# A change to a kernel

A Trainium2 kernel in raw Bass. Each change is traced through the code before it is run; then its result is given, and at the end why.

## The inputs

From the reference program:

~~~python
D_MODEL = 4096
BATCH = 1
SEQ = 256
DEPTH = 2
HEAD_DIM = 128
D_MIX = D_MODEL
BRANCH_WIDTH = D_MIX // 4
GLA_HEADS = BRANCH_WIDTH // HEAD_DIM
GLA_DK = HEAD_DIM // 2
GLA_DV = HEAD_DIM
GLA_RANK = 16
GLA_TAU = 16.0
GLA_CHUNK = 64
SWA_HEADS = BRANCH_WIDTH // HEAD_DIM
SWA_KV_HEADS = SWA_HEADS // 4
SWA_GROUP = SWA_HEADS // SWA_KV_HEADS
SWA_WINDOW = 128
DIFF_HEADS = BRANCH_WIDTH // HEAD_DIM
DIFF_DQK = HEAD_DIM // 2
DIFF_DV = HEAD_DIM
Q_BLOCK = 128
LRU_WIDTH = BRANCH_WIDTH
LRU_BLOCKS = BRANCH_WIDTH // HEAD_DIM
LRU_BLOCK_DIM = LRU_WIDTH // LRU_BLOCKS
LRU_C = 8.0
CONV_WIDTH = 4
NORM_EPS = 1e-6
IN_SPLITS = (
    GLA_HEADS * GLA_DK, GLA_HEADS * GLA_DK, GLA_HEADS * GLA_DV, GLA_RANK,
    SWA_HEADS * HEAD_DIM, SWA_KV_HEADS * HEAD_DIM, SWA_KV_HEADS * HEAD_DIM,
    DIFF_HEADS * 2 * DIFF_DQK, DIFF_HEADS * 2 * DIFF_DQK, DIFF_HEADS * DIFF_DV,
    LRU_WIDTH, D_MIX,
)
D_IN = sum(IN_SPLITS)
kernel_name = 'hybrid_parallel_heads_block'
~~~

The reference program's inputs, by name, type and shape:

~~~text
x: float32 [1, 256, 4096]
norm_w: float32 [2, 4096]
w_in: float32 [2, 4096, 11792]
w_out: float32 [2, 4096, 4096]
gla_w_up: float32 [2, 16, 512]
gla_b_up: float32 [2, 512]
gla_norm_w: float32 [2, 128]
swa_q_norm: float32 [2, 128]
swa_k_norm: float32 [2, 128]
swa_sinks: float32 [2, 8]
diff_q_norm: float32 [2, 64]
diff_k_norm: float32 [2, 64]
diff_lq1: float32 [2, 64]
diff_lk1: float32 [2, 64]
diff_lq2: float32 [2, 64]
diff_lk2: float32 [2, 64]
diff_out_norm: float32 [2, 128]
lru_conv_w: float32 [2, 4, 1024]
lru_conv_b: float32 [2, 1024]
lru_w_r: float32 [2, 8, 128, 128]
lru_b_r: float32 [2, 1024]
lru_w_i: float32 [2, 8, 128, 128]
lru_b_i: float32 [2, 1024]
lru_lambda: float32 [2, 1024]
~~~

## The kernel

This version passes the check below. Parts that the changes do not touch are left out, as marked.

~~~python
import math
from contextlib import ExitStack
import concourse.bass as bass
from concourse import mybir
F32 = mybir.dt.float32
F32R = mybir.dt.float32r
ALU = mybir.AluOpType
ACT = mybir.ActivationFunctionType
AX = mybir.AxisListType
P = 128
def hybrid_trunk(nc, x, norm_w, w_in, w_out, gla_w_up, gla_b_up, gla_norm_w,
                 swa_q_norm, swa_k_norm, swa_sinks, diff_q_norm, diff_k_norm,
                 diff_lq1, diff_lk1, diff_lq2, diff_lk2, diff_out_norm,
                 lru_conv_w, lru_conv_b, lru_w_r, lru_b_r, lru_w_i, lru_b_i, lru_lambda, out):
    DEPTH, D, D_IN = w_in.shape
    SEQ = x.shape[1]
    T = SEQ // P
    KT = D // P
    NC = 512
    KG = 2
    NG = KT // KG
    RAW, HI, LO = 4, 4, 4
    RANK = gla_w_up.shape[1]
    AR = 2 * RANK
    BW = D // 4
    DK = 64
    HEADS = BW // P
    GLA_QK = HEADS * DK
    EPS = 1e-6
    TAU = 16.0
    MASKED = 1e30
    assert (T, KT, NG, HEADS, RANK) == (2, 32, 16, 8, 16)
    C_A = 2 * GLA_QK + BW
    C_SWA = C_A + RANK
    C_DIFF = C_SWA + BW + 2 * 2 * P
    C_RX = C_DIFF + 3 * BW
    C_GATE = C_RX + BW
    assert C_GATE + D == D_IN
    J_GQ, J_GK, J_GV, J_SQ, J_RX, J_KV, J_DQ, J_DK, J_DV, J_GATE, J_OUT, CHUNKS = \
        0, 1, 2, (4, 8), (5, 7), 6, 9, 11, 13, 15, 23, 31
    IN_COLS = ([i * NC for i in range(4)] + [C_SWA, C_RX, C_SWA + 2 * NC, C_RX + NC, C_SWA + NC]
               + [C_DIFF + i * NC for i in range(6)] + [C_GATE + i * NC for i in range(8)])
    J_GLA, J_KEYS, J_SWA, J_DIFF = J_GV + 2, J_KV + 1, J_KV + 2, J_GATE + 1
    N_ROWS = 13 + 5 * DEPTH
    DIFF_PE = ({0: "turn", 1: "scores", 5: "wT", 6: "o"}, {7: "turn", 8: "scores", 12: "wT", 13: "o"})
    DIFF_ACT = ({3: "turned", 6: "exp", 9: "out"}, {10: "turned", 12: "exp", 15: "out"})
    DIFF_DVE = ({4: "scores", 6: "w", 7: "wT"}, {11: "scores", 12: "w", 14: "wT"})
    TAIL_SPLIT = {0: 9, 1: 10, 2: 11, 3: 12, 4: 13, 8: 14, 10: 15}
    Q_NORM, Q_LRU, Q_SQ, Q_SK, Q_DQ, Q_DK, Q_LAM, Q_YS, Q_SINK, Q_SLOPE, NQ = \
        0, 32, 104, 105, 106, 107, 108, 112, 144, 152, 160
    ctx = ExitStack()
    with ctx:
        def sb(name, shape, dt=F32):
            return ctx.enter_context(nc.sbuf_tensor(name, shape, dt))
        def sem(name):
            return ctx.enter_context(nc.semaphore(name))
        A = sb("act", [P, KT, 2, SEQ], F32R)
        F = sb("act_T", [P, KT * SEQ])
        YB = sb("mix_Y", [P, T * D])
# ... lines 60 to 62 left out
        stage = sb("stage", [P, T, NC])
        wa = sb("wa", [P, KT, AR], F32R)
# ... lines 65 to 70 left out
        par = sb("par", [P, DEPTH, NQ])
        rstd = sb("rstd", [P, T])
# ... lines 73 to 76 left out
        MIX = sb("mix", [P, 4352])
        Y = YB[:, 0:6 * BW].rearrange("p (t n) -> p t n", t=T)
        x_in_sb = YB[:, :].rearrange("p (t n) -> p t n", t=T)
        rx = YB[:, 6 * BW:].rearrange("p (h n) -> p h n", h=HEADS)
        gq = F[:, 0:1024].rearrange("p (t n) -> p t n", t=T)
        gk = F[:, 1024:2048].rearrange("p (t n) -> p t n", t=T)
        kT_swa = F[:, 2048:2560]
        skv = F[:, 3072:4096].rearrange("p (t n) -> p t n", t=T)
        dk = F[:, 4096:6144].rearrange("p (t n) -> p t n", t=T)
        dv = F[:, 6144:8192].rearrange("p (t n) -> p t n", t=T)
        def cut(base, size):
            return MIX[:, base:base + size]
# ... lines 89 to 101 left out
        wa_raw = cut(3584, KT * RANK).rearrange("p (k n) -> p k n", k=KT)
# ... lines 103 to 124 left out
        main = [ctx.enter_context(nc.psum_tensor(f"main{t}", [P, NC], F32)) for t in range(T)]
        M = [ctx.enter_context(nc.psum_tensor(f"mixer{k}", [P, NC], F32)) for k in range(6)]
        norm_in, rows_in = sem("norm_in"), sem("rows_in")
# ... lines 128 to 131 left out
        w_hi_ready, w_lo_ready, w_used = sem("w_hi_ready"), sem("w_lo_ready"), sem("w_used")
        a_hi, a_lo = sem("act_hi_ready"), sem("act_lo_ready")
        main0_ready, main_free = sem("main0_ready"), sem("main_free")
        wa_landed, wa_hi_ready, wa_lo_ready = sem("wa_landed"), sem("wa_hi_ready"), sem("wa_lo_ready")
        gate_mult, gate_T, gate_F = sem("gate_mult"), sem("gate_turned"), sem("gate_ready")
        gla_zero, diff_zero = sem("gla_zero"), sem("diff_zero")
        rx_out, rx_T, rx_F = sem("rx_out"), sem("rx_turned"), sem("rx_copied")
        a_sum, a_copied, a_ready, a_up = sem("a_summed"), sem("a_copied"), sem("a_ready"), sem("a_up")
        inv_zero, inv_ready = sem("inv_zero"), sem("inv_ready")
        G = {n: sem("gla_" + n) for n in
             "logit e l1 min g sums exps dec qkd kst turned U qkT S AT ATcopied ATmasked o sq ssq ln rstd y".split()}
        S = {n: sem("swa_" + n) for n in
             "sq ssq ln rstd qn turned qT scores s max neg p sink den rden pT pTc o y".split()}
        K = {n: sem("swak_" + n) for n in "ssq ln rstd kn turned kT".split()}
        L = {n: sem("lru_" + n) for n in
             "w_landed c0 c1 c2 xc gates r i t a ln1 d ix sf u h".split()}
        DF = {n: sem("diff_" + n) for n in
# ... lines 149 to 154 left out
        rs_sum, rs_ln, rs_ready = sem("rs_sum"), sem("rs_ln"), sem("rs_ready")
        block = ctx.enter_context(nc.Block())
        X_PIECES = ((0, NC // 2), (NC // 2, NC // 2)) + tuple((i * NC, NC) for i in range(1, 8))
        def piece_of(q):
            return q if q < 2 else q // 2 + 1
        def group(layer, j, g):
            return (layer * CHUNKS + j) * NG + g
        def evacuated(layer, j):
            return (layer * CHUNKS + j + 1) * T
        def split_at(layer, stage_of, g):
            return (layer * 2 + stage_of) * NG + g + 1
        LAST = DEPTH - 1
        @block.sync
        def _(sp):
            def weights(layer, j, g):
                n = group(layer, j, g)
                rows = slice(g * KG * P, (g + 1) * KG * P)
                if j < J_OUT:
                    src = w_in[layer, rows, IN_COLS[j]:IN_COLS[j] + NC]
                else:
                    src = w_out[layer, rows, (j - J_OUT) * NC:(j - J_OUT + 1) * NC]
                if n >= RAW:
                    sp.wait_ge(w_lo_ready, n - RAW + 1)
                sp.dma_start(w_raw[:, n % RAW, :, :], src.rearrange("(k p) n -> p k n", p=P)
                             ).then_inc(w_landed[n % RAW], 16)
            def x_piece(i):
                base, size = X_PIECES[i]
                cols = slice(base, base + size)
                sp.dma_start(x_in_sb[:, :, cols], x[0, :, cols].rearrange("(t p) n -> p t n", p=P)
                             ).then_inc(x_in[i], 16)
# ... lines 185 to 201 left out
            for t in range(T):
                sp.wait_ge(x_added, DEPTH * 8 * T - T + t + 1)
                sp.dma_start(out[0, t * P:(t + 1) * P, D - NC:D], x_new[:, t, :]).then_inc(end_stored, 16)
            sp.wait_ge(end_stored, 16 * T)
            sp.wait_ge(x_stored, 16 * (DEPTH * 8 - 1))
        @block.gpsimd
        def _(pool):
            pool.memset(ident[:, :], 0.0).then_inc(consts, 1)
            pool.wait_ge(consts, 1)
            pool.affine_select(out=ident[:, :], in_=ident[:, :], compare_op=ALU.not_equal, fill=1.0,
                               base=0, pattern=[[-1, P]], channel_multiplier=1).then_inc(consts, 1)
            def rows(dst, src):
                pool.dma_start(dst, src).then_inc(rows_in, 16)
            r1, r2 = MIX[:, 0:128], MIX[0:76, 128:256]
            rows(r1[64:128, :], lru_conv_w.rearrange("l w (n p) -> (l w n) p", p=P))
            for q, src in enumerate((lru_conv_b, lru_b_r, lru_b_i, lru_lambda)):
                rows(r2[16 * q:16 * q + 16, :], src.rearrange("l (n p) -> (l n) p", p=P))
            for q, src in enumerate((gla_norm_w, swa_q_norm, swa_k_norm, diff_out_norm)):
                rows(r2[64 + 2 * q:66 + 2 * q, :], src)
            for q, src in enumerate((diff_q_norm, diff_k_norm)):
                for c in range(2):
                    rows(r2[72 + 2 * q:74 + 2 * q, c * DK:(c + 1) * DK], src)
            pool.memset(par[:, :, Q_LAM + 1:Q_YS], 0.0)
            for h in range(HEADS):
                pool.memset(par[:, :, Q_SLOPE + h:Q_SLOPE + h + 1], -2.0 ** -(h + 1.0)).then_inc(consts, 1)
            for l in range(DEPTH):
                rows(par[:, l, Q_SINK:Q_SINK + HEADS], swa_sinks[l, :].partition_broadcast(P))
                for q, src in enumerate((diff_lq1, diff_lk1, diff_lq2, diff_lk2)):
                    rows(cut(512 + (4 * l + q) * DK, DK), src[l, :].partition_broadcast(P))
            pool.memset(tri[:, :], 1.0 / TAU).then_inc(consts, 1)
            pool.memset(suf[:, :], 1.0 / TAU).then_inc(consts, 1)
            pool.memset(chunk1[:, :], 0.0).then_inc(consts, 1)
            pool.iota(dist[:, 0:P], pattern=[[-1, P]], base=0, channel_multiplier=1,
                      allow_small_or_imprecise_dtypes=True).then_inc(consts, 1)
            pool.iota(dist[:, P:3 * P], pattern=[[-1, 2 * P]], base=P, channel_multiplier=1,
                      allow_small_or_imprecise_dtypes=True).then_inc(consts, 1)
            pool.wait_ge(consts, 7 + HEADS)
            pool.affine_select(out=tri[:, :], in_=tri[:, :], compare_op=ALU.is_ge, fill=0.0,
                               base=0, pattern=[[1, P]], channel_multiplier=-1).then_inc(consts, 1)
# ... lines 241 to 244 left out
            pool.affine_select(out=dist[:, P:3 * P], in_=dist[:, P:3 * P], compare_op=ALU.is_ge,
                               fill=MASKED, base=P, pattern=[[-1, 2 * P]],
                               channel_multiplier=1).then_inc(consts, 1)
            pool.wait_ge(consts, 11 + HEADS)
            pool.memset(tri[0:DK, DK:P], 0.0).then_inc(consts, 1)
            pool.memset(suf[DK:P, 0:DK], 0.0).then_inc(consts, 1)
            for c in range(2):
                pool.memset(chunk1[c * DK:(c + 1) * DK, c:c + 1], 1.0 / TAU).then_inc(consts, 1)
            def load_rank(layer):
                for q in range(2):
                    pool.dma_start(g_wup[q * RANK:(q + 1) * RANK, :], gla_w_up[layer, :, :]).then_inc(a_up, 16)
                pool.dma_start(g_wup[AR:AR + 1, :], gla_b_up[layer:layer + 1, :]).then_inc(a_up, 16)
                pool.dma_start(wa_raw, w_in[layer, :, C_A:C_A + RANK].rearrange(
                    "(k p) n -> p k n", p=P)).then_inc(wa_landed, 16)
            def mask_intra(layer, i):
                u = layer * 4 + i
                AT = g_AT.rearrange("p (u i) -> p u i", u=4)
                pool.wait_ge(G["ATcopied"], u + 1)
                pool.affine_select(out=AT, in_=AT, compare_op=ALU.is_ge, fill=0.0, base=0,
                                   pattern=[[0, 4], [1, P]], channel_multiplier=-1).then_inc(G["ATmasked"], 1)
                pool.wait_ge(G["ATmasked"], u * 2 + 1)
                pool.memset(AT[0:DK, :, DK:P], 0.0).then_inc(G["ATmasked"], 1)
            def load_x(layer, i):
                f = layer * 8 + i
                if i == 0:
                    pool.wait_ge(DF["y"], layer * 8 + 8)
                elif f:
                    pool.wait_ge(x_added, f * T)
                src = x if layer == 0 else out
                if layer:
                    pool.wait_ge(x_stored, ((layer - 1) * 8 + i + 1) * 16)
                pool.dma_start(x_old, src[0, :, i * NC:(i + 1) * NC].rearrange("(t p) n -> p t n", p=P)
                               ).then_inc(x_loaded, 16)
            def store_x(layer, i):
                pool.wait_ge(x_added, (layer * 8 + i + 1) * T)
                pool.dma_start(out[0, :, i * NC:(i + 1) * NC].rearrange("(t p) n -> p t n", p=P), x_new
                               ).then_inc(x_stored, 16)
            load_rank(0)
            for layer in range(DEPTH):
                for i in range(4):
                    mask_intra(layer, i)
# ... lines 286 to 292 left out
        def _(act):
            def split_hi(layer, stage_of, g):
                if stage_of:
                    act.wait_ge(gate_F, layer * 16 + g + 1)
                    act.wait_ge(w_used, group(layer, J_OUT - 1, g) + 1)
                else:
                    act.wait_ge(x_F, (layer - 1) * 16 + g + 1)
                    act.wait_ge(w_used, group(layer - 1, CHUNKS - 1, g) + 1)
                base = Q_YS if stage_of else Q_NORM
                for k in range(KG * g, KG * g + KG):
                    ins = act.activation(A[:, k, 0, :], F[:, k * SEQ:(k + 1) * SEQ], ACT.Copy,
                                         scale=par[:, layer, base + k:base + k + 1])
                ins.then_inc(a_hi, 1)
            def split_input_hi(q):
                act.wait_ge(x_T, q + 1)
                for k in range(KG):
                    kt = KG * q + k
                    ins = act.activation(A[:, kt, 0, :], M[2 + q % 4][:, k * SEQ:(k + 1) * SEQ], ACT.Copy,
                                         scale=par[:, 0, Q_NORM + kt:Q_NORM + kt + 1])
                ins.then_inc(a_hi, 1)
            def hi(layer, j, g):
                n = group(layer, j, g)
                act.wait_ge(w_landed[n % RAW], 16 * (n // RAW + 1))
                if n >= HI:
                    act.wait_ge(w_used, n - HI + 1)
                act.activation(w_hi[:, n % HI, :, :], w_raw[:, n % RAW, :, :],
                               ACT.Copy).then_inc(w_hi_ready, 1)
            def evacuate(layer, j, dst, func):
                n = layer * CHUNKS + j
                act.wait_ge(main0_ready, n + 1)
                act.activation(dst[:, 0, :], main[0][:, :], func, scale=rstd[:, 0:1]).then_inc(main_free, 1)
                act.wait_ge(w_used, n * NG + NG)
                act.activation(dst[:, 1, :], main[1][:, :], func, scale=rstd[:, 1:2]).then_inc(main_free, 1)
            def rsqrt(dst, src, n, ln, done, u):
                act.activation(dst, src, ACT.Ln, scale=1.0 / n, bias=eps[:, :]).then_inc(ln, 1)
                act.wait_ge(ln, u)
                act.activation(dst, dst, ACT.Exp, scale=-0.5).then_inc(done, 1)
            def gla(u, g):
                if g == 4:
# ... lines 332 to 336 left out
                    act.wait_ge(G["e"], u * 2 + 1)
                    act.activation(g_e, g_e, ACT.Exp, scale=-1.0).then_inc(G["e"], 1)
                    act.wait_ge(G["e"], u * 2 + 2)
                    act.activation(g_l1, g_e, ACT.Ln, bias=one[:, :]).then_inc(G["l1"], 1)
# ... lines 341 to 348 left out
                if g == 10:
                    act.wait_ge(G["turned"], u + 1)
                    act.activation(g_q0[0:DK, :], M[3][0:DK, 0:256], ACT.Copy)
                    act.activation(g_q1[DK:P, :], M[3][DK:P, 0:256], ACT.Copy)
                    act.activation(g_kT, M[3][:, 256:512], ACT.Copy).then_inc(G["qkT"], 1)
                if g == 15:
                    act.wait_ge(G["o"], u + 1)
# ... lines 356 to 358 left out
            def swa_keys(layer, g):
                if g == 7:
                    act.wait_ge(K["ssq"], layer + 1)
                    rsqrt(s_sm[:, 4:8], s_sm[:, 0:4], P, K["ln"], K["rstd"], layer + 1)
                if g == 13:
                    act.wait_ge(K["turned"], layer + 1)
                    act.activation(kT_swa, M[2][:, :], ACT.Copy, scale=par[:, layer, Q_SK:Q_SK + 1]).then_inc(K["kT"], 1)
# ... lines 366 to 383 left out
                def p(q):
                    return par[:, layer, Q_LRU + 8 * q + i:Q_LRU + 8 * q + i + 1]
# ... lines 386 to 440 left out
            def gate_out(layer, i, g, hooks=(8, 10)):
                if g in hooks and i < 6:
                    half = hooks.index(g)
                    act.wait_ge(gate_T, layer * 16 + i * 2 + half + 1)
                    base = i * 1024 + half * 512
                    act.activation(F[:, base:base + 512], M[5][:, :], ACT.Copy).then_inc(gate_F, 1)
            def copy_rx(layer, i, half, bank):
                act.wait_ge(rx_T, layer * 4 + i * 2 + half + 1)
                h = 4 * i + 2 * half
                act.activation(rx[:, h:h + 2, :], M[bank][:, :].rearrange("p (h n) -> p h n", h=2),
                               ACT.Copy).then_inc(rx_F, 1)
            def square_x(layer, i):
                f = layer * 8 + i
                act.wait_ge(x_added, (f + 1) * T)
                for t in range(T):
                    act.activation(x_sq, x_new[:, t, :], ACT.Square,
                                   accum_out=ssq[:, t, i:i + 1]).then_inc(x_sq_act, 1)
                    act.wait_ge(x_sq_act, 8 + f * T + t + 1)
            def copy_x(layer, i, half):
                f = layer * 8 + i
                act.wait_ge(x_T, NG + f * 2 + half + 1)
                base = i * 1024 + half * 512
                act.activation(F[:, base:base + 512], M[half][:, :], ACT.Copy).then_inc(x_F, 1)
            def first_chunk(g):
                if g < NG - 1:
                    split_input_hi(g + 1)
                if 4 <= g < 12:
                    i = g - 4
                    if i == 0:
                        act.wait_ge(x_in[0], 16)
                    act.wait_ge(x_in[i + 1], 16)
                    if i:
                        act.wait_ge(x_sq_act, i)
                    act.activation(stage[:, 1, :], x_in_sb[:, 1, i * NC:(i + 1) * NC], ACT.Square,
                                   accum_out=ssq[:, 1, i:i + 1]).then_inc(x_sq_act, 1)
                if g == 12:
                    act.wait_ge(wa_landed, 16)
                    act.activation(wa[:, :, 0:RANK], wa_raw, ACT.Copy).then_inc(wa_hi_ready, 1)
                if g == 14:
                    act.wait_ge(rs_sum, 1)
                    rsqrt(rstd[:, :], small[:, 30:32], D, rs_ln, rs_ready, 1)
            def next_chunk(layer, g):
                if g < 5:
                    split_hi(layer, 0, g + 9)
                if g == 5:
                    square_x(layer - 1, 7)
                if g == 7:
                    act.wait_ge(wa_landed, layer * 16 + 16)
                    act.activation(wa[:, :, 0:RANK], wa_raw, ACT.Copy).then_inc(wa_hi_ready, 1)
                if g in (8, 9):
                    copy_x(layer - 1, 7, g - 8)
                if g in (10, 11):
                    split_hi(layer, 0, g + 4)
                if g == 12:
                    act.wait_ge(rs_sum, layer + 1)
                    rsqrt(rstd[:, :], small[:, 30:32], D, rs_ln, rs_ready, layer + 1)
            def project(layer, j, g):
                if g != 1 or not 1 <= j <= J_OUT:
                    return
                done = j - 1
                if done == J_GQ:
                    evacuate(layer, done, gq, ACT.Copy)
                elif done == J_GK:
                    evacuate(layer, done, gk, ACT.Copy)
                elif done < J_GV + 2:
                    base = (done - J_GV) * NC
                    evacuate(layer, done, Y[:, :, base:base + NC], ACT.Copy)
                elif done in J_SQ:
                    base = J_SQ.index(done) * NC + BW
                    evacuate(layer, done, Y[:, :, base:base + NC], ACT.Copy)
                elif done in J_RX:
                    i = J_RX.index(done)
                    if i:
                        act.wait_ge(rx_T, layer * 4 + 2)
                    elif layer:
                        act.wait_ge(gate_T, layer * 16)
                    evacuate(layer, done, stage, ACT.Copy)
                    act.wait_ge(main_free, (layer * CHUNKS + done) * T + T)
                    act.sem_inc(rx_out, 1)
                elif done == J_KV:
                    evacuate(layer, done, skv, ACT.Copy)
                elif done < J_DK:
                    base = (done - J_DQ) * NC + 2 * BW
                    evacuate(layer, done, Y[:, :, base:base + NC], ACT.Copy)
                elif done < J_DV:
                    base = (done - J_DK) * NC
                    evacuate(layer, done, dk[:, :, base:base + NC], ACT.Copy)
                elif done < J_GATE:
                    base = (done - J_DV) * NC
                    evacuate(layer, done, dv[:, :, base:base + NC], ACT.Copy)
                else:
                    if done > J_GATE:
                        act.wait_ge(gate_T, layer * 16 + (done - J_GATE) * 2)
                    else:
                        act.wait_ge(rx_T, layer * 4 + 4)
                    evacuate(layer, done, stage, ACT.Silu)
                    act.preload_act_table_set("natural_log_exp_and_others")
            act.dma_start(MIX[0:64, 0:128], norm_w.rearrange("l (k p) -> (l k) p", p=P)).then_inc(norm_in, 16)
            act.preload_act_table_set("natural_log_exp_and_others")
            act.wait_ge(norm_ready, 1)
            split_input_hi(0)
            for layer in range(DEPTH):
                for j in range(CHUNKS):
                    for g in range(NG):
                        hi(layer, j, g)
                        project(layer, j, g)
                        if j == 0 and layer == 0:
                            first_chunk(g)
                        if j == 0 and layer:
                            next_chunk(layer, g)
                        if j == 1 and layer == 0 and g in (7, 9):
                            act.wait_ge(par_exp_in, 1 if g == 7 else 2)
                            if g == 7:
                                act.activation(small[:, 0:4], small[:, 0:4], ACT.Exp).then_inc(par_exp, 1)
                            else:
                                act.activation(cut(1600, 16), cut(1600, 16), ACT.Exp, scale=-1.0).then_inc(par_exp, 1)
                        if j == 1 and g == 3:
                            act.wait_ge(a_sum, layer + 1)
                            act.activation(g_aT, M[1][0:AR + 1, 0:256], ACT.Copy).then_inc(a_copied, 1)
                        if J_GLA <= j < J_GLA + 4:
                            gla(layer * 4 + j - J_GLA, g)
# ... lines 562 to 593 left out
        def _(dve):
            def split_lo(layer, stage_of, g):
                dve.wait_ge(a_hi, split_at(layer, stage_of, g))
                base = Q_YS if stage_of else Q_NORM
                for k in range(KG * g, KG * g + KG):
                    ins = dve.scalar_tensor_tensor(
                        out=A[:, k, 1, :], in0=F[:, k * SEQ:(k + 1) * SEQ], scalar=par[:, layer, base + k:base + k + 1],
                        in1=A[:, k, 0, :].bitcast(F32), op0=ALU.mult, op1=ALU.subtract)
                ins.then_inc(a_lo, 1)
            def split_input_lo(q):
                dve.wait_ge(a_hi, q + 1)
                for k in range(KG):
                    kt = KG * q + k
                    ins = dve.scalar_tensor_tensor(
                        out=A[:, kt, 1, :], in0=M[2 + q % 4][:, k * SEQ:(k + 1) * SEQ],
                        scalar=par[:, 0, Q_NORM + kt:Q_NORM + kt + 1],
                        in1=A[:, kt, 0, :].bitcast(F32), op0=ALU.mult, op1=ALU.subtract)
                ins.then_inc(a_lo, 1)
            def lo(layer, j, g):
                n = group(layer, j, g)
                dve.wait_ge(w_hi_ready, n + 1)
                if n >= LO:
                    dve.wait_ge(w_used, n - LO + 1)
                dve.tensor_tensor(w_lo[:, n % LO, :, :], w_raw[:, n % RAW, :, :],
                                  w_hi[:, n % HI, :, :].bitcast(F32), ALU.subtract).then_inc(w_lo_ready, 1)
            def v3(a):
                return a.rearrange("p (t n) -> p t n", t=T)
# ... lines 621 to 736 left out
                def p(q):
                    return par[:, layer, Q_LRU + 8 * q + i:Q_LRU + 8 * q + i + 1]
# ... lines 739 to 757 left out
            def gate_mult_h(layer, i, g, hooks=(7, 9)):
                if g in hooks and i >= 6:
                    half = hooks.index(g)
                    dve.wait_ge(gate_T, layer * 16 + i * 2 + half + 1)
                    base = i * 1024 + half * 512
                    h = 4 * (i - 6) + 2 * half
                    dve.tensor_tensor(F[:, base:base + 512].rearrange("p (h n) -> p h n", h=2),
                                      M[5][:, :].rearrange("p (h n) -> p h n", h=2), rx[:, h:h + 2, :],
                                      ALU.mult).then_inc(gate_F, 1)
# ... lines 767 to 819 left out
            def gate_mult_y(layer, i):
                dve.wait_ge(main_free, evacuated(layer, J_GATE + i))
                dve.tensor_tensor(stage[:, :, :], stage[:, :, :], Y[:, :, i * NC:(i + 1) * NC],
                                  ALU.mult).then_inc(gate_mult, 1)
            def add_x(layer, i):
                f = layer * 8 + i
                n = layer * CHUNKS + i + J_OUT
                dve.wait_ge(x_loaded, f * 16 + 16)
                if f:
                    dve.wait_ge(x_stored, f * 16)
                if layer < LAST and i:
                    dve.wait_ge(x_F, f * 2)
                for t in range(T):
                    if t == 0:
                        dve.wait_ge(main0_ready, n + 1)
                    else:
                        dve.wait_ge(w_used, n * NG + NG)
                    dve.tensor_tensor(x_new[:, t, :], x_old[:, t, :], main[t][:, :], ALU.add).then_inc(main_free, 1)
                    dve.wait_ge(main_free, n * T + t + 1)
                    dve.sem_inc(x_added, 1)
            def x_rms(layer):
                dve.wait_ge(x_sq_act, 8 + layer * 16)
                if layer == 0:
                    dve.wait_ge(x_sq_dve, 8)
                dve.tensor_reduce(small[:, 30:32], ssq[:, :, :], AX.X, ALU.add).then_inc(rs_sum, 1)
            def invert_rms(layer):
                dve.memset(inv_rms[:, :, :], 0.0).then_inc(inv_zero, 1)
                dve.wait_ge(rs_ready, layer + 1)
                dve.wait_ge(inv_zero, layer + 1)
                dve.reciprocal(inv_rms[:, :, AR:AR + 1], rstd[:, :].unsqueeze(2)).then_inc(inv_ready, 1)
            def rank_lo(layer):
                dve.wait_ge(wa_hi_ready, layer + 1)
                dve.tensor_tensor(wa[:, :, RANK:AR], wa_raw, wa[:, :, 0:RANK].bitcast(F32),
                                  ALU.subtract).then_inc(wa_lo_ready, 1)
            def first_chunk(g):
                if g < NG - 1:
                    split_input_lo(g + 1)
                if 4 <= g < 12:
                    i = g - 4
                    if i == 0:
                        dve.wait_ge(x_in[0], 16)
                    dve.wait_ge(x_in[i + 1], 16)
                    if i:
                        dve.wait_ge(x_sq_dve, i)
                    xp = x_in_sb[:, 0, i * NC:(i + 1) * NC]
                    dve.tensor_tensor_reduce(stage[:, 0, :], xp, xp, 1.0, 0.0, ALU.mult, ALU.add,
                                             ssq[:, 0, i:i + 1]).then_inc(x_sq_dve, 1)
                if g == 13:
                    x_rms(0)
                if g == 14:
                    rank_lo(0)
                if g == 15:
                    invert_rms(0)
            def next_chunk(layer, g):
                if g < 5:
                    split_lo(layer, 0, g + 9)
                if g == 1:
                    add_x(layer - 1, 7)
                if g == 8:
                    rank_lo(layer)
                if g in (10, 11):
                    split_lo(layer, 0, g + 4)
                if g == 9:
                    x_rms(layer)
                if g == 13:
                    invert_rms(layer)
            chain = [0]
            def link(ins):
                chain[0] += 1
                ins.then_inc(par_chain, 1)
                dve.wait_ge(par_chain, chain[0])
            e, s, s2, a = cut(1600, 16), cut(1616, 16), cut(1632, 16), cut(1648, 16)
            lam = cut(1584, 16)
            def parameters(g):
                m1 = M[3]
                if g == 2:
                    dve.wait_ge(rows_in, N_ROWS * 16)
                    lq = cut(512, 512).rearrange("p (l q n) -> p l q n", l=2, q=4)
                    for l in range(DEPTH):
# ... lines 899 to 955 left out
                if g == 15:
                    dve.wait_ge(consts, 15 + HEADS)
                    link(dve.tensor_scalar(dist_swa[:, :], dist[:, :], float(P), MASKED, ALU.is_ge, ALU.mult))
                    link(dve.tensor_tensor(dist_swa[:, :], dist_swa[:, :], dist[:, :], ALU.max))
# ... lines 960 to 962 left out
            dve.wait_ge(norm_turned, 1)
            dve.tensor_copy(par[:, :, Q_NORM:Q_NORM + KT], M[0][:, 0:64].rearrange("p (l k) -> p l k", l=2)
                            ).then_inc(norm_ready, 1)
            dve.wait_ge(norm_ready, 1)
            split_input_lo(0)
            for layer in range(DEPTH):
                for j in range(CHUNKS):
                    for g in range(NG):
                        lo(layer, j, g)
                        if j == 0 and layer == 0:
                            first_chunk(g)
                        if j == 0 and layer:
                            next_chunk(layer, g)
                        if j == 1 and layer == 0:
                            parameters(g)
                        if j == 1 and g == 4:
                            dve.wait_ge(a_copied, layer + 1)
                            dve.tensor_tensor(g_aT[0:AR, :], g_aT[0:AR, :], M[1][0:AR, 256:512], ALU.add).then_inc(a_ready, 1)
                        if j == J_GLA - 1 and g == 8:
# ... lines 982 to 1021 left out
        def _(pe):
            def mm(out_, lhsT, rhs, start, stop):
                return pe.matmul(out_, lhsT, rhs, start=start, stop=stop, skip_group_check=True)
# ... lines 1025 to 1039 left out
            def turn_input(q):
                if q < 2 or q % 2 == 0:
                    pe.wait_ge(x_in[piece_of(q)], 16)
                if q >= 4:
                    pe.wait_ge(a_lo, q - 3)
                for k in range(KG):
                    for t in range(T):
                        c = KG * q + k
                        ins = pe.transpose(M[2 + q % 4][:, (2 * k + t) * P:(2 * k + t + 1) * P],
                                           x_in_sb[:, t, c * P:(c + 1) * P], ident[:, :])
                ins.then_inc(x_T, 1)
            def turn_x(layer, i, half):
                f = layer * 8 + i
                pe.wait_ge(x_added, (f + 1) * T)
                if f:
                    pe.wait_ge(x_F, f * 2 - 1 + half)
                for k in range(2):
                    for t in range(T):
                        c = 2 * half + k
                        ins = pe.transpose(M[half][:, (2 * k + t) * P:(2 * k + t + 1) * P],
                                           x_new[:, t, c * P:(c + 1) * P], ident[:, :])
                ins.then_inc(x_T, 1)
            def rank(layer):
                pe.wait_ge(inv_ready, layer + 1)
                if layer:
                    pe.wait_ge(x_F, layer * 16)
                for t in range(T):
                    mm(M[1][0:AR + 1, t * P:(t + 1) * P], inv_rms[:, t, :], ident[:, :], t == 0, True)
                pe.wait_ge(wa_lo_ready, layer + 1)
                for k in range(KT):
                    if k == 0:
                        for q in range(2):
                            mm(M[1][0:AR, q * SEQ:(q + 1) * SEQ], wa[:, k, :], A[:, k, q, :], False, False)
                    else:
                        ins = mm(M[1][0:AR, :], wa[:, k, :], A[:, k, :, :].rearrange("p q n -> p (q n)"),
                                 False, k == KT - 1)
                ins.then_inc(a_sum, 1)
            def turn_rx(layer, i, half, bank):
                pe.wait_ge(rx_out, layer * 2 + i + 1)
                if i == 0:
                    pe.wait_ge(G["S"], (layer * 4 + J_RX[0] + 1 - J_GLA) * 3 + 3)
                else:
                    pe.wait_ge(rx_F, layer * 4 + 2 + half)
                for k in range(2):
                    for t in range(T):
                        c = 2 * half + k
                        ins = pe.transpose(M[bank][:, (2 * k + t) * P:(2 * k + t + 1) * P],
                                           stage[:, t, c * P:(c + 1) * P], ident[:, :])
                ins.then_inc(rx_T, 1)
# ... lines 1089 to 1173 left out
            def lru(layer, i, g):
                u = layer * 8 + i
                if g == 6:
                    pe.wait_ge(L["xc"], u + 1)
                    pe.wait_ge(L["w_landed"], u * 32 + 32)
                    if u:
                        pe.wait_ge(L["i"], u)
                    mm(M[5][:, 0:256], l_w[:, 0, :], l_xc, True, True)
                    mm(M[5][:, 256:512], l_w[:, 1, :], l_xc, False, True).then_inc(L["gates"], 1)
            def diff(layer, head, s):
# ... lines 1184 to 1203 left out
                if s == "o":
# ... lines 1205 to 1209 left out
                    mm(M[4][:, P:2 * P], d_wT[:, P:2 * P], dv[:, 0, hcol:hcol + P], False, False)
                    mm(M[4][:, P:2 * P], d_wT[:, 2 * P:3 * P], dv[:, 1, hcol:hcol + P], False, True).then_inc(DF["o"], 1)
            def turn_gated(layer, i, g):
                hooks = (4, 7) if i < 6 else (3, 6)
                if g in hooks:
# ... lines 1215 to 1217 left out
                    else:
                        pe.wait_ge(main_free, evacuated(layer, J_GATE + i))
                    if layer * 16 + i * 2 + half:
                        pe.wait_ge(gate_F, layer * 16 + i * 2 + half)
                    for k in range(2):
                        for t in range(T):
                            c = 2 * half + k
                            ins = pe.transpose(M[5][:, (2 * k + t) * P:(2 * k + t + 1) * P],
                                               stage[:, t, c * P:(c + 1) * P], ident[:, :])
                    ins.then_inc(gate_T, 1)
            pe.wait_ge(consts, 2)
            pe.wait_ge(norm_in, 16)
            pe.transpose(M[0][:, 0:64], MIX[0:64, 0:P], ident[0:64, 0:64]).then_inc(norm_turned, 1)
            for q in range(2):
                turn_input(q)
            for layer in range(DEPTH):
                for j in range(CHUNKS):
                    for g in range(NG):
                        n = group(layer, j, g)
                        pe.wait_ge(w_lo_ready, n + 1)
                        if j in (0, J_OUT):
                            pe.wait_ge(a_lo, split_at(layer, j == J_OUT, g))
                        chunk_group(layer, j, g).then_inc(w_used, 1)
                        if j == 0 and layer == 0 and g + 2 < NG:
                            turn_input(g + 2)
                        if j == 0 and layer and g in (4, 5):
                            turn_x(layer - 1, 7, g - 4)
                        if j == 0 and g == NG - 1:
                            rank(layer)
                        if j == 1 and layer == 0 and g == 0:
                            pe.wait_ge(rows_in, N_ROWS * 16)
                            pe.transpose(M[2][:, 0:P], MIX[:, 0:P], ident[:, :])
                            pe.transpose(M[3][:, 0:76], MIX[0:76, P:2 * P], ident[0:76, 0:76]).then_inc(par_turned, 1)
                        if J_GLA <= j < J_GLA + 4:
                            gla(layer, j - J_GLA, g)
# ... lines 1253 to 1273 left out
_INS = ['x', 'norm_w', 'w_in', 'w_out', 'gla_w_up', 'gla_b_up', 'gla_norm_w', 'swa_q_norm', 'swa_k_norm',
        'swa_sinks', 'diff_q_norm', 'diff_k_norm', 'diff_lq1', 'diff_lk1', 'diff_lq2', 'diff_lk2',
        'diff_out_norm', 'lru_conv_w', 'lru_conv_b', 'lru_w_r', 'lru_b_r', 'lru_w_i', 'lru_b_i', 'lru_lambda']
def kernel(**inputs):
# ... lines 1278 to 1283 left out
    for name in _INS:
        a = _np.ascontiguousarray(inputs[name])
        arrays[f"in_{name}"] = a
        args.append(nc.dram_tensor(f"in_{name}", a.shape, _mybir.dt.from_np(a.dtype), kind="ExternalInput").ap())
    shape = inputs['x'].shape
    args.append(nc.dram_tensor("out", shape, _mybir.dt.from_np(_np.dtype('float32')), kind="ExternalOutput").ap())
# ... lines 1290 to 1293 left out
~~~

## The check

Each version is built for the chip and then run in the instruction-level simulator with its race detector on. The run must end, and the outputs must be finite and agree with the reference within bounds. A version can fail by a data race, a semaphore race, a deadlock, NaN or inf, wrong values, a read of memory that it has not written, or a refusal by the build. The simulator fills memory that was never written with NaN and refuses most reads of bytes that still belong to an earlier tile.

## Change 1, to the kernel above

~~~diff
--- before.py
+++ after.py
@@ -40,6 +40,7 @@
         0, 1, 2, (4, 8), (5, 7), 6, 9, 11, 13, 15, 23, 31
     IN_COLS = ([i * NC for i in range(4)] + [C_SWA, C_RX, C_SWA + 2 * NC, C_RX + NC, C_SWA + NC]
                + [C_DIFF + i * NC for i in range(6)] + [C_GATE + i * NC for i in range(8)])
+    J_RANK = J_GV
     J_GLA, J_KEYS, J_SWA, J_DIFF = J_GV + 2, J_KV + 1, J_KV + 2, J_GATE + 1
     N_ROWS = 13 + 5 * DEPTH
     DIFF_PE = ({0: "turn", 1: "scores", 5: "wT", 6: "o"}, {7: "turn", 8: "scores", 12: "wT", 13: "o"})
@@ -210,24 +211,9 @@
             pool.wait_ge(consts, 1)
             pool.affine_select(out=ident[:, :], in_=ident[:, :], compare_op=ALU.not_equal, fill=1.0,
                                base=0, pattern=[[-1, P]], channel_multiplier=1).then_inc(consts, 1)
-            def rows(dst, src):
-                pool.dma_start(dst, src).then_inc(rows_in, 16)
-            r1, r2 = MIX[:, 0:128], MIX[0:76, 128:256]
-            rows(r1[64:128, :], lru_conv_w.rearrange("l w (n p) -> (l w n) p", p=P))
-            for q, src in enumerate((lru_conv_b, lru_b_r, lru_b_i, lru_lambda)):
-                rows(r2[16 * q:16 * q + 16, :], src.rearrange("l (n p) -> (l n) p", p=P))
-            for q, src in enumerate((gla_norm_w, swa_q_norm, swa_k_norm, diff_out_norm)):
-                rows(r2[64 + 2 * q:66 + 2 * q, :], src)
-            for q, src in enumerate((diff_q_norm, diff_k_norm)):
-                for c in range(2):
-                    rows(r2[72 + 2 * q:74 + 2 * q, c * DK:(c + 1) * DK], src)
             pool.memset(par[:, :, Q_LAM + 1:Q_YS], 0.0)
             for h in range(HEADS):
                 pool.memset(par[:, :, Q_SLOPE + h:Q_SLOPE + h + 1], -2.0 ** -(h + 1.0)).then_inc(consts, 1)
-            for l in range(DEPTH):
-                rows(par[:, l, Q_SINK:Q_SINK + HEADS], swa_sinks[l, :].partition_broadcast(P))
-                for q, src in enumerate((diff_lq1, diff_lk1, diff_lq2, diff_lk2)):
-                    rows(cut(512 + (4 * l + q) * DK, DK), src[l, :].partition_broadcast(P))
             pool.memset(tri[:, :], 1.0 / TAU).then_inc(consts, 1)
             pool.memset(suf[:, :], 1.0 / TAU).then_inc(consts, 1)
             pool.memset(chunk1[:, :], 0.0).then_inc(consts, 1)
@@ -279,6 +265,22 @@
                 pool.wait_ge(x_added, (layer * 8 + i + 1) * T)
                 pool.dma_start(out[0, :, i * NC:(i + 1) * NC].rearrange("(t p) n -> p t n", p=P), x_new
                                ).then_inc(x_stored, 16)
+            pool.wait_ge(w_used, 6)
+            def rows(dst, src):
+                pool.dma_start(dst, src).then_inc(rows_in, 16)
+            r1, r2 = MIX[:, 0:128], MIX[0:76, 128:256]
+            rows(r1[64:128, :], lru_conv_w.rearrange("l w (n p) -> (l w n) p", p=P))
+            for q, src in enumerate((lru_conv_b, lru_b_r, lru_b_i, lru_lambda)):
+                rows(r2[16 * q:16 * q + 16, :], src.rearrange("l (n p) -> (l n) p", p=P))
+            for q, src in enumerate((gla_norm_w, swa_q_norm, swa_k_norm, diff_out_norm)):
+                rows(r2[64 + 2 * q:66 + 2 * q, :], src)
+            for q, src in enumerate((diff_q_norm, diff_k_norm)):
+                for c in range(2):
+                    rows(r2[72 + 2 * q:74 + 2 * q, c * DK:(c + 1) * DK], src)
+            for l in range(DEPTH):
+                rows(par[:, l, Q_SINK:Q_SINK + HEADS], swa_sinks[l, :].partition_broadcast(P))
+                for q, src in enumerate((diff_lq1, diff_lk1, diff_lq2, diff_lk2)):
+                    rows(cut(512 + (4 * l + q) * DK, DK), src[l, :].partition_broadcast(P))
             load_rank(0)
             for layer in range(DEPTH):
                 for i in range(4):
@@ -317,12 +319,13 @@
                     act.wait_ge(w_used, n - HI + 1)
                 act.activation(w_hi[:, n % HI, :, :], w_raw[:, n % RAW, :, :],
                                ACT.Copy).then_inc(w_hi_ready, 1)
-            def evacuate(layer, j, dst, func):
+            def evacuate(layer, j, t, dst, func):
                 n = layer * CHUNKS + j
-                act.wait_ge(main0_ready, n + 1)
-                act.activation(dst[:, 0, :], main[0][:, :], func, scale=rstd[:, 0:1]).then_inc(main_free, 1)
-                act.wait_ge(w_used, n * NG + NG)
-                act.activation(dst[:, 1, :], main[1][:, :], func, scale=rstd[:, 1:2]).then_inc(main_free, 1)
+                if t == 0:
+                    act.wait_ge(main0_ready, n + 1)
+                else:
+                    act.wait_ge(w_used, n * NG + NG)
+                act.activation(dst[:, t, :], main[t][:, :], func, scale=rstd[:, t:t + 1]).then_inc(main_free, 1)
             def rsqrt(dst, src, n, ln, done, u):
                 act.activation(dst, src, ACT.Ln, scale=1.0 / n, bias=eps[:, :]).then_inc(ln, 1)
                 act.wait_ge(ln, u)
@@ -473,9 +476,6 @@
                         act.wait_ge(x_sq_act, i)
                     act.activation(stage[:, 1, :], x_in_sb[:, 1, i * NC:(i + 1) * NC], ACT.Square,
                                    accum_out=ssq[:, 1, i:i + 1]).then_inc(x_sq_act, 1)
-                if g == 12:
-                    act.wait_ge(wa_landed, 16)
-                    act.activation(wa[:, :, 0:RANK], wa_raw, ACT.Copy).then_inc(wa_hi_ready, 1)
                 if g == 14:
                     act.wait_ge(rs_sum, 1)
                     rsqrt(rstd[:, :], small[:, 30:32], D, rs_ln, rs_ready, 1)
@@ -484,9 +484,6 @@
                     split_hi(layer, 0, g + 9)
                 if g == 5:
                     square_x(layer - 1, 7)
-                if g == 7:
-                    act.wait_ge(wa_landed, layer * 16 + 16)
-                    act.activation(wa[:, :, 0:RANK], wa_raw, ACT.Copy).then_inc(wa_hi_ready, 1)
                 if g in (8, 9):
                     copy_x(layer - 1, 7, g - 8)
                 if g in (10, 11):
@@ -494,56 +491,65 @@
                 if g == 12:
                     act.wait_ge(rs_sum, layer + 1)
                     rsqrt(rstd[:, :], small[:, 30:32], D, rs_ln, rs_ready, layer + 1)
-            def project(layer, j, g):
-                if g != 1 or not 1 <= j <= J_OUT:
-                    return
+            def project(layer, j, t):
                 done = j - 1
                 if done == J_GQ:
-                    evacuate(layer, done, gq, ACT.Copy)
+                    if t == 0:
+                        act.wait_ge(rs_ready, layer + 1)
+                    evacuate(layer, done, t, gq, ACT.Copy)
                 elif done == J_GK:
-                    evacuate(layer, done, gk, ACT.Copy)
+                    evacuate(layer, done, t, gk, ACT.Copy)
                 elif done < J_GV + 2:
                     base = (done - J_GV) * NC
-                    evacuate(layer, done, Y[:, :, base:base + NC], ACT.Copy)
+                    evacuate(layer, done, t, Y[:, :, base:base + NC], ACT.Copy)
                 elif done in J_SQ:
                     base = J_SQ.index(done) * NC + BW
-                    evacuate(layer, done, Y[:, :, base:base + NC], ACT.Copy)
+                    evacuate(layer, done, t, Y[:, :, base:base + NC], ACT.Copy)
                 elif done in J_RX:
                     i = J_RX.index(done)
-                    if i:
+                    if t == 0 and i:
                         act.wait_ge(rx_T, layer * 4 + 2)
-                    elif layer:
+                    elif t == 0 and layer:
                         act.wait_ge(gate_T, layer * 16)
-                    evacuate(layer, done, stage, ACT.Copy)
-                    act.wait_ge(main_free, (layer * CHUNKS + done) * T + T)
-                    act.sem_inc(rx_out, 1)
+                    evacuate(layer, done, t, stage, ACT.Copy)
+                    if t:
+                        act.wait_ge(main_free, evacuated(layer, done))
+                        act.sem_inc(rx_out, 1)
                 elif done == J_KV:
-                    evacuate(layer, done, skv, ACT.Copy)
+                    evacuate(layer, done, t, skv, ACT.Copy)
                 elif done < J_DK:
                     base = (done - J_DQ) * NC + 2 * BW
-                    evacuate(layer, done, Y[:, :, base:base + NC], ACT.Copy)
+                    evacuate(layer, done, t, Y[:, :, base:base + NC], ACT.Copy)
                 elif done < J_DV:
                     base = (done - J_DK) * NC
-                    evacuate(layer, done, dk[:, :, base:base + NC], ACT.Copy)
+                    evacuate(layer, done, t, dk[:, :, base:base + NC], ACT.Copy)
                 elif done < J_GATE:
                     base = (done - J_DV) * NC
-                    evacuate(layer, done, dv[:, :, base:base + NC], ACT.Copy)
+                    evacuate(layer, done, t, dv[:, :, base:base + NC], ACT.Copy)
                 else:
-                    if done > J_GATE:
-                        act.wait_ge(gate_T, layer * 16 + (done - J_GATE) * 2)
-                    else:
-                        act.wait_ge(rx_T, layer * 4 + 4)
-                    evacuate(layer, done, stage, ACT.Silu)
-                    act.preload_act_table_set("natural_log_exp_and_others")
+                    if t == 0:
+                        act.preload_act_table_set("silu_and_others")
+                        if done > J_GATE:
+                            act.wait_ge(gate_T, layer * 16 + (done - J_GATE) * 2)
+                        else:
+                            act.wait_ge(rx_T, layer * 4 + 4)
+                    evacuate(layer, done, t, stage, ACT.Silu)
+                    if t:
+                        act.preload_act_table_set("natural_log_exp_and_others")
             act.dma_start(MIX[0:64, 0:128], norm_w.rearrange("l (k p) -> (l k) p", p=P)).then_inc(norm_in, 16)
             act.preload_act_table_set("natural_log_exp_and_others")
+            hi(0, 0, 0)
             act.wait_ge(norm_ready, 1)
             split_input_hi(0)
             for layer in range(DEPTH):
                 for j in range(CHUNKS):
                     for g in range(NG):
-                        hi(layer, j, g)
-                        project(layer, j, g)
+                        if layer or j:
+                            hi(layer, j, g)
+                        elif g < NG - 1:
+                            hi(0, 0, g + 1)
+                        if 1 <= j <= J_OUT and g < T:
+                            project(layer, j, g)
                         if j == 0 and layer == 0:
                             first_chunk(g)
                         if j == 0 and layer:
@@ -554,7 +560,10 @@
                                 act.activation(small[:, 0:4], small[:, 0:4], ACT.Exp).then_inc(par_exp, 1)
                             else:
                                 act.activation(cut(1600, 16), cut(1600, 16), ACT.Exp, scale=-1.0).then_inc(par_exp, 1)
-                        if j == 1 and g == 3:
+                        if j == J_RANK - 1 and g == 12:
+                            act.wait_ge(wa_landed, layer * 16 + 16)
+                            act.activation(wa[:, :, 0:RANK], wa_raw, ACT.Copy).then_inc(wa_hi_ready, 1)
+                        if j == J_RANK + 1 and g == 3:
                             act.wait_ge(a_sum, layer + 1)
                             act.activation(g_aT, M[1][0:AR + 1, 0:256], ACT.Copy).then_inc(a_copied, 1)
                         if J_GLA <= j < J_GLA + 4:
@@ -866,8 +875,6 @@
                                              ssq[:, 0, i:i + 1]).then_inc(x_sq_dve, 1)
                 if g == 13:
                     x_rms(0)
-                if g == 14:
-                    rank_lo(0)
                 if g == 15:
                     invert_rms(0)
             def next_chunk(layer, g):
@@ -875,8 +882,6 @@
                     split_lo(layer, 0, g + 9)
                 if g == 1:
                     add_x(layer - 1, 7)
-                if g == 8:
-                    rank_lo(layer)
                 if g in (10, 11):
                     split_lo(layer, 0, g + 4)
                 if g == 9:
@@ -963,19 +968,25 @@
             dve.wait_ge(norm_turned, 1)
             dve.tensor_copy(par[:, :, Q_NORM:Q_NORM + KT], M[0][:, 0:64].rearrange("p (l k) -> p l k", l=2)
                             ).then_inc(norm_ready, 1)
+            lo(0, 0, 0)
             dve.wait_ge(norm_ready, 1)
             split_input_lo(0)
             for layer in range(DEPTH):
                 for j in range(CHUNKS):
                     for g in range(NG):
-                        lo(layer, j, g)
+                        if layer or j:
+                            lo(layer, j, g)
+                        elif g < NG - 1:
+                            lo(0, 0, g + 1)
                         if j == 0 and layer == 0:
                             first_chunk(g)
                         if j == 0 and layer:
                             next_chunk(layer, g)
                         if j == 1 and layer == 0:
                             parameters(g)
-                        if j == 1 and g == 4:
+                        if j == J_RANK - 1 and g == 14:
+                            rank_lo(layer)
+                        if j == J_RANK + 1 and g == 4:
                             dve.wait_ge(a_copied, layer + 1)
                             dve.tensor_tensor(g_aT[0:AR, :], g_aT[0:AR, :], M[1][0:AR, 256:512], ALU.add).then_inc(a_ready, 1)
                         if j == J_GLA - 1 and g == 8:
@@ -1242,7 +1253,7 @@
                             turn_input(g + 2)
                         if j == 0 and layer and g in (4, 5):
                             turn_x(layer - 1, 7, g - 4)
-                        if j == 0 and g == NG - 1:
+                        if j == J_RANK and g == NG - 1:
                             rank(layer)
                         if j == 1 and layer == 0 and g == 0:
                             pe.wait_ge(rows_in, N_ROWS * 16)
~~~

### Trace

1. Hunks in order:
- `J_RANK = J_GV`, which is 2.
- Pool: the `rows` DMAs (into MIX, `par` sinks; `rows_in`) move below the constants, behind `pool.wait_ge(w_used, 6)`, ahead of `load_rank(0)`.
- ACT `evacuate` takes `t`; main[t], `main0_ready`, `w_used`, `main_free`.
- ACT `first_chunk`/`next_chunk` lose the copy of `wa_raw` into `wa`; it goes to j=1, g=12.
- ACT `project` runs at g=0 (t=0) and g=1 (t=1); new `rs_ready` wait; new preload of `silu_and_others`.
- ACT and DVE: `hi`/`lo` run one group ahead in chunk 0 of layer 0.
- The `g_aT` copy moves to j=3, g=3.
- DVE: `rank_lo` moves to j=1, g=14; the `g_aT` add to j=3, g=4.
- PE: `rank` moves to j=2, g=15.

2. Pool rows. Could Pool wait on something that needs rows? `w_used` reaches 6 when PE finishes group 5 of chunk 0. That needs `consts` >= 2 (the identity, issued before the wait), `norm_in`, x pieces, weights and splits with the norm columns of `par`. None reads a row DMA. The first printed reader is PE at j=1, g=0, `pe.wait_ge(rows_in, N_ROWS * 16)`. The count is 1+4+4+4 = 13, plus 5 per layer for two layers: 23, equal to `13 + 5 * DEPTH`. Only the full total is waited for, so out-of-order DMA completion does no harm.

3. Bytes of those DMAs. `r1[64:128]` is partitions 64 to 127; the norm DMA fills partitions 0 to 63 of the same columns, read by the early transpose of `MIX[0:64, 0:P]`. `r2` is columns 128 to 255, the lambda vectors columns 512 to 1023, `wa_raw` 3584 to 4095. These are disjoint. In `par`, sinks are columns 144 to 151, the Pool memset covers 109 to 111, slopes 152 to 159, norms 0 to 31. The moved block carried no `consts` increment: 2+8+3+2 = 15 still meets `pool.wait_ge(consts, 7 + HEADS)`.

4. `hi`/`lo` lookahead. Before the loop n=0; at g=0 n=1; at g=14 n=15; at g=15 none; j=1, g=0 gives n=16. Each n is issued once, in order. Does the lookahead starve PE? At g=7, n=8 waits `w_used` >= 5, i.e. group 4 done, which needs `a_lo` >= 5. Activation split 4 was issued at g=3 on ACT and DVE, so it precedes. At g=14, n=15 needs `w_used` 12, i.e. group 11 and split 11, issued at g=10. DVE's early `lo(0, 0, 0)` follows the copy that increments `norm_ready`, while ACT's `hi(0, 0, 0)` waits only on `w_landed`; no circle. SP refills n only after `w_lo_ready` n-3, so slot reuse still follows both readers.

5. `turn_input` with the lookahead: `turn_input(q)` waits `a_lo` q-3 before reusing M[2+q%4], and `split_input_hi(g+1)` needs `x_T` g+2, made after PE group g-1. PE group g-1 needs `w_lo_ready` g; weight group g-1 is earlier in every queue. Satisfiable.

6. Evacuation. At j, g=0, ACT waits `main0_ready` for chunk j-1 after `hi(layer, j, 0)`. Every `hi` of chunk j-1 is already issued, so PE group 15 of j-1 has its weights as far as ACT is concerned. At g=1, `hi` n=16j+1 needs `w_used` 16j-2, then t=1 waits 16j. The `main_free` increments remain t=0 then t=1, so `evacuated` and the `rx_out` wait, `(n+1)*T`, keep their meaning. `chunk_group` and several mixer hooks are left out, so a hidden hook before (j-1, 15) needing ACT's (j, 0) hook cannot be ruled out from print; the printed DIFF tables do not place an ACT hook at 0.

7. `rstd` before its first evacuation: ACT's own Exp at j=0, g=14 (layer 1: g=12) increments `rs_ready`, and `act.wait_ge(rs_ready, layer + 1)` now stands before the t=0 read. That is the semaphore needed for a same-engine result used as `scale`: the Trainium skill's VectorE page reports a stale read of exactly this kind without one.

8. Earlier write of destinations. Layer 1, `gq` half 0 writes F[0:512] at j=1, g=0. Do the splits still read F? `main0_ready` for chunk 0 follows group 15, which waited `a_lo` for split 15, so all F readers are done. For `stage`: gate chunk 16 (t=0 at j=17) waits `gate_T` layer*16+2, both transposes of the earlier gate; the first gate waits `rx_T` layer*4+4; rx i=1 waits `rx_T` layer*4+2. Every t=1 write follows the same waits in ACT order. First use of `stage` at j=6 follows the squares through `x_sq_dve`, `x_rms`, `rs_sum`, which ACT waited for.

9. Silu tables: set loaded at t=0, `natural_log_exp_and_others` restored after t=1. Between them only g=0 hooks run; at j=23, g=0 that may include a `TAIL_SPLIT` copy, and the ScalarE page puts copy in every set. It also says the back end loads a set ahead of any activation needing it. The name `silu_and_others` itself is not listed there; the Trainium skill does not say whether it exists.

10. `wa` chain. Landing is waited for at j=1, g=12 (`wa_landed` 16, then 32). DVE `rank_lo` at g=14 waits `wa_hi_ready` layer+1; PE `rank` at j=2 waits `wa_lo_ready`. All earlier in loop order. Overwrite of `wa` in layer 1: ACT waited `a_sum` at j=3 of layer 0, and DVE's part follows `wa_hi_ready` from that ACT. Do `parameters` bytes reach `wa_raw`, now alive through j=1? Printed uses end at column 1664; lines 899 to 955 are left out.

11. `rank` operands. A still holds layer input at j=2: the stage-1 split overwrites it only after `w_used` of chunk J_OUT-1. `inv_rms` is rewritten in the next layer after DVE's `a_copied` wait. M[1]: layer 1's `copy_x` is covered by `x_F` 16; the parameter transposes use M[2] and M[3]. The accumulation starts with `t == 0` clearing the bank for both quadrants of 33 rows; the later matmuls add or overwrite as before.

12. `g_aT` at j=3: ACT waits `a_sum`, DVE waits `a_copied` and adds M[1][0:32, 256:512], raising `a_ready`. GLA begins at j=4, and DVE's extra block at j=3, g=8 comes after the add. PE at j=4 cannot pass `w_lo_ready` 65, which is issued after that add. The hidden `gla` lines are where `a_ready` would be waited for.

13. Forecast: no printed line yields a failure. The riskiest new access is the later `rank` in M[1] with its `g_aT` consumers just before GLA, closed by `a_sum`, `a_copied` and `a_ready` being served at j=3. Residual doubt lies with the hidden mixer hooks and the table-set name. The change is expected to pass.

Verdict before the run: it passes the check (chance of passing: 85 in 100).

### Result

The version passed the check. It also gave the right result on a Trainium2 chip.

## Why change 1 passed

A near version failed with a data race:

~~~text
RaceCondition: Single-core race (core 0)
READ(rstd) without proper synchronization with prior op WRITE(rstd) which is Activation instruction #59, but this READ is only synchronized with Activation instructions through #58.
Prior Instruction I-2340 : ACT Activation wait:S[rs_ln]>=1 out=[dt.float32@rstd_set:[[2, 128], [1, 2]]] in=[dt.float32@rstd_set:[[2, 128], [1, 2]], 0, -0.5, 0] func=ActivationFunctionType.Exp  update:S[rs_ready]++1
[cut]
~~~

From that version to this one:

~~~diff
--- before.py
+++ after.py
@@ -495,4 +495,6 @@
                 done = j - 1
                 if done == J_GQ:
+                    if t == 0:
+                        act.wait_ge(rs_ready, layer + 1)
                     evacuate(layer, done, t, gq, ACT.Copy)
                 elif done == J_GK:
~~~

The weakest place is the read of `rstd` in `evacuate(0, 0, 0, gq, ACT.Copy)` at j=1, g=0. `act.wait_ge(rs_ready, layer + 1)` keeps it right: the Exp in `rsqrt` increments `rs_ready`.

The near version lacks only that wait. Its message names Activation #59, the Exp that writes `rstd`, as unordered with the read, and ordering reached only #58, likely the Ln behind the `rs_ln` wait.

The earlier kernel had no such wait but was protected indirectly. `hi(0, 0, 15)` stood at g=15, behind the Exp of g=14. `main0_ready` for chunk 0 needs PE group 15, which needs `w_lo_ready` 16 and so `w_hi_ready` 16, an increment by an activation issued after the Exp. (That `main0_ready` comes from group 15 is likely; `chunk_group` is left out.) The lookahead moves `hi(0, 0, 15)` to g=14, ahead of the Exp, so that chain no longer covers it. In layer 1 `hi(1, 0, 15)` still follows the Exp of g=12.

The rule comes from the message: issue order on ACT does not order a read after an earlier ACT write. Bass's rules agree, calling same-engine waits often required.

The trace in hindsight. Step 7 decided it: it found the `rs_ready` wait and called it needed. It did not see that the lookahead of step 4 removed the old protection.

Step 7, "exactly this kind", is false: the page measured a `tensor_reduce` statistic and a ScalarE accumulator output used by the next op; here an Exp output is read with `hi(0, 1, 0)` in between.

Step 13, "riskiest new access is the later `rank`", is false: it is the `rstd` read, as the near run shows.

Step 9, "only g=0 hooks run", is false: `hi(layer, j, 1)` also runs before the t=1 Silu, but it is an `ACT.Copy`, so the step's conclusion stands.

Steps 6, 10 and 12 rested partly on left-out lines, step 9 on an unlisted table-set name; the pass settles those doubts for this version.

To carry over. When weight conversions are moved ahead on an engine, check which same-engine results were ordered only because a later conversion's semaphore implied them, and whether each reader now follows a wait or an explicit drain that covers the writer, as the `rs_ready` wait does here.
